# A change to a kernel

A Trainium2 kernel in raw Bass for eight cores. Each change is traced through the code before it is run; then its result is given, and at the end why.

## The inputs

From the reference program:

~~~python
D_MODEL = 2048
BATCH = 4
SEQ = 2048
DEPTH = 1
HEAD_DIM = 128
MEM_LEN = 256
ATT_GROUPS = ((128, 1), (512, 4), (2048, 16))
ATT_HEADS_PER_GROUP = 4
N_ATT_GROUPS = len(ATT_GROUPS)
ATT_WIDTH = N_ATT_GROUPS * ATT_HEADS_PER_GROUP * HEAD_DIM
ATT_OUT_WIDTH = ATT_HEADS_PER_GROUP * HEAD_DIM
ATT_BLOCK = 128
HG_HEADS = 8
HG_KEY = 128
HG_VAL = 128
HG_WIDTH = HG_HEADS * HG_KEY
HG_CHUNK = 64
N_BRANCH = 2
IN_WIDTH = 3 * ATT_WIDTH + 4 * HG_WIDTH + N_BRANCH * D_MODEL
CROSS_HEADS = 4
CROSS_WIDTH = CROSS_HEADS * HEAD_DIM
D_FF = int(math.ceil(8 * D_MODEL / 3 / 256) * 256)
RMS_EPS = 1e-6
kernel_name = "hybrid_dilated_attn_hgrn2_gated_block"
def setup_inputs(seed: int = 0) -> dict:
    key = jax.random.key(seed)
    ks = jax.random.split(key, 20)
    nrm = lambda k, shape, fan_in: jax.random.normal(k, shape, jnp.float32) * (fan_in ** -0.5)
    gain = lambda k, shape: 1.0 + 0.02 * jax.random.normal(k, shape, jnp.float32)
    return {
        "x": jax.random.normal(ks[0], (BATCH, SEQ, D_MODEL), jnp.float32),
        "mem": jax.random.normal(ks[1], (BATCH, MEM_LEN, D_MODEL), jnp.float32),
        "ln_mix_w": gain(ks[2], (DEPTH, D_MODEL)),
        "w_in": nrm(ks[3], (DEPTH, D_MODEL, IN_WIDTH), D_MODEL),
        "hg_norm_w": gain(ks[4], (DEPTH, HG_VAL)),
        "hg_lower_bounds": 0.1 * jax.random.normal(ks[5], (DEPTH + 1, HG_WIDTH), jnp.float32),
        "w_branch_a": nrm(ks[6], (DEPTH, ATT_OUT_WIDTH, D_MODEL), ATT_OUT_WIDTH),
        "w_branch_b": nrm(ks[7], (DEPTH, HG_WIDTH, D_MODEL), HG_WIDTH),
        "w_out": nrm(ks[8], (DEPTH, D_MODEL, D_MODEL), D_MODEL),
        "ln_cross_w": gain(ks[9], (DEPTH, D_MODEL)),
        "ln_mem_w": gain(ks[10], (DEPTH, D_MODEL)),
        "wq_cross": nrm(ks[11], (DEPTH, D_MODEL, CROSS_WIDTH), D_MODEL),
        "wkv_cross": nrm(ks[12], (DEPTH, D_MODEL, 2 * CROSS_WIDTH), D_MODEL),
        "wo_cross": nrm(ks[13], (DEPTH, CROSS_WIDTH, D_MODEL), CROSS_WIDTH),
        "ln_ffn_w": gain(ks[14], (DEPTH, D_MODEL)),
        "w1": nrm(ks[15], (DEPTH, D_MODEL, D_FF), D_MODEL),
        "w3": nrm(ks[16], (DEPTH, D_MODEL, D_FF), D_MODEL),
        "w2": nrm(ks[17], (DEPTH, D_FF, D_MODEL), D_FF),
        "ln_final_w": gain(ks[18], (D_MODEL,)),
    }
~~~

## The kernel

This version passes the check below. Parts that the changes do not touch are left out, as marked.

~~~python
import itertools
import numpy as np
from contextlib import ExitStack
import concourse.bass as bass
import concourse.mybir as mybir
from concourse.bass_utils import run_bass_kernel_spmd
F32 = mybir.dt.float32
BF16 = mybir.dt.bfloat16
AF = mybir.ActivationFunctionType
ALU = mybir.AluOpType
D = 2048
T = 1024
EPS = 1e-6
NW = 7
SCALE = 128.0 ** -0.5
# ... lines 16 to 28 stand in the diff
def sl(start, n, step=1):
    return slice(start, start + (n - 1) * step + 1, step)
class Plan:
    def __init__(self):
        self.steps = []
        self.bank = {}
        self.uses = [0] * 8
        self.evac = {}
        self.n_evac = 0
        self.slot = {}
# ... lines 39 to 41 left out
        self.older = {}
# ... lines 43 to 46 left out
    def step(self, *s):
        self.steps.append(s)
    def banks(self, *b):
        self.rot = [list(b), 0]
    def group(self, key, b=None, loads=(), eng=None):
# ... lines 52 to 54 left out
        self.bank[key] = (b, self.uses[b])
# ... lines 56 to 61 left out
        self.evac[key] = eng
        return key
    def load(self, name, ndma=1):
        if name in self.slot:
            return
        if self.n_slot % NW == self.held:
            self.n_slot += 1
        k = self.n_slot % NW
        self.n_slot += 1
        self.slot[name] = k
        self.ndma[name] = ndma
        self.older[name] = self.inslot[k]
        self.inslot[k] = name
        self.step("load", name)
    def build(self):
# ... lines 77 to 80 left out
        self.output()
        self.cross()
# ... lines 83 to 108 stand in the diff
    def run(self, dense):
        for _ in dense:
            pass
    def att_proj(self, u, nm, i):
        key = ("ap", u, nm, i)
        self.group(key, loads=[("aqk", u)], eng="dve" if u < 2 else "alt")
        n = pieces(u, nm)[i][1]
        for q4 in range(4):
            self.step(*key, q4)
            yield n / 512 * 4 * MM512
    def att_v(self, pg, k):
        key = ("avt", pg, k)
        self.group(key, loads=[("av", pg)], eng="dve" if pg == 0 else "alt")
        for i in range(len(v_pairs(pg % 3)[k])):
            self.step(*key, i)
            yield 16 * MM512 / 2
    def att_qk(self, u):
        for i in range(2):
            yield from self.att_proj(u, "q", i)
        for i in range(2):
            yield from self.att_proj(u, "k", i)
    def att_own_v(self, pg):
        for k in range(4):
            yield from self.att_v(pg, k)
# ... lines 133 to 159 left out
            self.step("ao", u)
        yield
# ... lines 162 to 174 stand in the diff
            for m in range(4):
                next(own)
# ... lines 177 to 191 stand in the diff
        self.load(("aqk", 8))
        self.run(self.att_qk(5))
# ... lines 194 to 212 left out
    def weave(self, dense, side, at):
        acc, n = 0.0, 0
        for c in dense:
            acc += c
            while n < len(at) and acc >= at[n]:
                next(side, None)
                n += 1
        for _ in side:
            pass
    def hg_dense(self, u):
        h, kind = divmod(u, 3)
        hp = h // 2
        def proj(nm, w):
            self.group(("hp", u, nm), BP[self.hgn % 3], loads=[("hg", hp, w)])
            self.hgn += 1
            for q4 in range(4):
                self.step("hp", u, nm, q4)
                yield 4 * MM512
        def vproj(n):
            for g in range(n // 4):
# ... lines 233 to 241 stand in the diff
                yield from proj(("f", th), "f")
            self.step("ew", u)
            yield from vproj(8)
# ... lines 245 to 348 left out
    def squares(self, nth, c, h):
# ... lines 350 to 354 left out
    def output(self):
# ... lines 356 to 363 left out
        for n, p in enumerate((1, 2, 3, 4, 5, 6, 7, 0)):
# ... lines 365 to 373 left out
            for h in range(2):
                for c in (2 * p, 2 * p + 1):
                    self.group(("wout", c, h), loads=[("wout", p)])
                    self.step("wout", c, h)
                    behind.append((c, h))
                    if len(behind) > 3:
                        self.squares(0, *behind.pop(0))
            if n in (2, 3):
                self.step("msq", n - 2)
            if n == 4:
                self.group(("mms",), 5)
                self.step("mnorm")
        self.behind = behind
    def memory(self):
        for hh in range(4):
# ... lines 389 to 395 left out
        for vb in range(2):
            for mt in range(2):
                self.group(("vc", vb, mt), loads=[("wkv", 2 + vb), ("mn", 0)], eng="act")
# ... lines 399 to 405 stand in the diff
        self.step("cs", hh, th)
    def c_pv(self, hh, th):
        self.group(("cd", hh, th), 5)
        self.group(("cn", hh, th), 4)
        self.step("cpv", hh, th)
    def cross(self):
        self.banks(0, 1, 2, 3, 4)
        self.memory()
        for i in range(2):
# ... lines 415 to 430 stand in the diff
        behind = []
        for h in range(2):
            for c in range(16):
                self.group(("wo", c, h), loads=[("wo", c // 8)])
                self.step("wo", c, h)
                behind.append((c, h))
                if len(behind) > 4:
# ... lines 438 to 443 stand in the diff
                for x in behind:
                    self.squares(1, *x)
# ... lines 446 to 458 stand in the diff
            self.c_pv(hh - 1, 1)
            yield
        self.c_pv(3, 1)
        yield
    def up(self, fb, j, th):
# ... lines 464 to 473 left out
    def down(self, fbs, c, t0, n):
        self.group(("dn", fbs[0], c, t0), loads=[("w2", fb) for fb in fbs])
# ... lines 476 to 483 stand in the diff
        self.norm_x(1, 1)
        for j in range(2):
            self.up(1, j, 0)
# ... lines 487 to 567 left out
    def tick(self, *key):
        self.n += self.by
        self.known[key] = self.n
        return self.sem, self.by
    def at(self, *key):
        return self.sem, self.known[key] if self.counted else 0
# ... lines 574 to 576 left out
    def tick(self, *key):
        return self.sems[self.plan.bank[key][0]], 1
    def at(self, *key):
        b, n = self.plan.bank[key]
        return self.sems[b], n + 1
    def before(self, *key):
        b, n = self.plan.bank[key]
        return self.sems[b], n
# ... lines 585 to 588 left out
    def wait_ge(self, sem, value):
        if value > self.seen.get(sem.name, 0):
            self.seen[sem.name] = value
            self.e.wait_ge(sem, value)
PLAN = Plan()
def build_with(known, counted):
    nc = bass.Bass("TRN2", target_bir_lowering=False)
    P = PLAN
# ... lines 597 to 599 left out
    xsub = din("xsub", [8, 128, 4096])
# ... lines 601 to 612 left out
    w1 = din("w1", [D, 5632])
    w3 = din("w3", [D, 5632])
# ... lines 615 to 624 left out
    with ExitStack() as st:
        def sb(name, shape, dt):
            return st.enter_context(nc.sbuf_tensor(name, shape, dt))
        def sem(name):
            return st.enter_context(nc.semaphore(name))
        def count(name, by=1):
            return Count(sem(name), known.setdefault(name, {}), counted, by)
        hT = sb("hT", [128, 2, 16, 1024], BF16)
        R = sb("R", [128, 16384], F32)
        wbuf = [sb("wb%d" % i, [128, 4096], BF16) for i in range(NW)]
        cf = sb("cf", [128, 1024], F32)
        cb = sb("cb", [128, 1152], BF16)
        lnc = sb("lnc", [128, 80], F32)
# ... lines 638 to 643 stand in the diff
        epsc = sb("epsc", [128, 1], F32)
        hgc = sb("hgc", [128, 24], F32)
        hdl = [sb("hdl%d" % i, [128, 16], F32) for i in range(2)]
        hgv = [sb("hgv%d" % i, [128, 8], F32) for i in range(2)]
        hU = [sb("hU%d" % i, [128, 128], F32) for i in range(2)]
        PB = [st.enter_context(nc.psum_tensor("P%d" % i, [128, 512], F32)) for i in range(8)]
        full = Banks([sem("full%d" % i) for i in range(8)], P)
        free = Banks([sem("free%d" % i) for i in range(8)], P)
        wfull = [count("wfull%d" % i, 16) for i in range(NW)]
        constant = count("constant", 16)
        constants_b = count("constants_b", 16)
        scan_full = count("scan_full", 16)
        hg_const = count("hg_const")
        st_full = [[count("st_full%d_%d" % (i, j), 16) for j in range(4)] for i in range(4)]
        front_act = count("front_act")
        front_dve = count("front_dve")
        front_pe = count("front_pe")
# ... lines 661 to 663 left out
        hg_act = count("hg_act")
# ... lines 665 to 668 left out
        mem_full = [count("mem_full%d" % i, 16) for i in range(2)]
        mem_act = count("mem_act")
        mem_dve = count("mem_dve")
# ... lines 672 to 677 stand in the diff
        x_scaled_pool = count("x_scaled_pool")
        c_rec = count("c_rec")
        y_done = [count("y_done%d" % i, 16) for i in range(4)]
        ident = cb[:, 0:128]
        ones = cb[:, 128:256]
# ... lines 683 to 691 left out
        staging = [R[:, 8192:12288], R[:, 12288:16384], Hprev[:, 0:8192].bitcast(F32), Hprev[:, 8192:16384].bitcast(F32)]
        sqb = [cf[:, i * 512:(i + 1) * 512].bitcast(BF16) for i in range(2)]
# ... lines 694 to 702 left out
        qcT = Hprev[:, 8192:12288].rearrange("p (h n) -> p h n", h=4)
# ... lines 704 to 706 left out
        sqx = [cf[:, z * 256:(z + 1) * 256].bitcast(BF16) for z in range(4)]
# ... lines 708 to 710 left out
        def hw(kc, w0, n, step=1):
# ... lines 712 to 724 left out
        def normed(n, h):
            if n == 2:
                return CHUNKS[h]
            return h * 512, 512
        def slot(u):
# ... lines 730 to 753 left out
        def loaded(load):
            return wfull[P.slot[load]].at(*load)
        def bank(*key):
            return PB[P.bank[key][0]]
# ... lines 758 to 764 stand in the diff
            return tmpf[h][:, :] if nth == 0 else tmpf[2 + h % 2][:, 0:normed(nth, h)[1]]
        def sub_buf(n):
            return n if n < 4 else 1
        def tensor_program(eng):
            pe = Engine(eng)
            def h_ready(w0, n, kc=15):
                if w0 < 1024:
                    last = 7 - w0 // 256
                else:
# ... lines 774 to 788 stand in the diff
                    key = s[:4]
                    w0, n = pieces(u, nm)[i]
                    if q4 == 0:
                        pe.wait_ge(*loaded(("aqk", u)))
                        pe.wait_ge(*free.before(*key))
# ... lines 794 to 970 left out
            def output(s):
# ... lines 972 to 974 left out
                pe.wait_ge(*loaded(load))
                pe.wait_ge(*free.before(*s))
# ... lines 977 to 980 left out
            def mean_square(s):
                nth, c, h = s[1:]
# ... lines 983 to 988 stand in the diff
                z = squares.index(s) % 4
                i = pe.e.matmul(bank(*key)[:, 0:n], ones, sqx[z][:, 0:n], start=s == first[0], stop=s == first[-1])
                i.then_inc(*(full.tick(*key) if s == first[-1] else x_ms.tick(*s[1:])))
            def memory_norm(s):
                pe.wait_ge(*free.before("mms"))
                for ch in range(2):
                    pe.wait_ge(*mem_act.at("sq", ch))
                    sq = mn()[:, ch * 2048:(ch + 1) * 2048].rearrange("p (a b) -> p a b", a=8)
# ... lines 997 to 999 left out
            def memory(s):
# ... lines 1001 to 1010 left out
                else:
# ... lines 1012 to 1014 left out
                    pe.wait_ge(*loaded(load))
# ... lines 1016 to 1018 left out
            def scaled(nth, h, kc):
# ... lines 1020 to 1034 stand in the diff
                    pe.wait_ge(*free.at("qc", hh, th))
                    for mt in range(2):
                        pe.wait_ge(*free.before("cs", hh, th, mt))
# ... lines 1038 to 1105 left out
            part = dict(norm=front, ap=attention, avt=attention, pv=attention, hp=recurrent,
                        hv=recurrent, side=recurrent, mg=merge, mo=merge, wout=output, ms=mean_square, mnorm=memory_norm, kc=memory, vc=memory,
                        qc=cross, cs=cross, cpv=cross, wo=cross, up=ffn, up0=ffn, dn=ffn)
# ... lines 1109 to 1112 left out
        def scalar_program(eng):
            act = Engine(eng)
            def evac(key, out, in_):
# ... lines 1116 to 1131 stand in the diff
                act.e.activation(out=rsb[n % 2], in_=bank("fms", n)[:, 0:256], func=AF.Ln, scale=1.0 / D, bias=epsc[:, 0:1]).then_inc(*free.tick("fms", n))
                act.wait_ge(*free.at("fms", n))
                act.e.activation(out=rsb[n % 2], in_=rsb[n % 2], func=AF.Exp, scale=-0.5).then_inc(*front_act.tick("rs", n))
# ... lines 1135 to 1164 left out
            def rms(u):
                d = slot(u)
                act.wait_ge(*free.at("ms", u))
                act.e.activation(out=d["r"], in_=tmpf[u % 2], func=AF.Ln, scale=1.0 / 128, bias=epsc[:, 0:1]).then_inc(*hg_act.tick("lnr", u))
                act.wait_ge(*hg_act.at("lnr", u))
                act.e.activation(out=d["r"], in_=d["r"], func=AF.Exp, scale=-0.5).then_inc(*hg_act.tick("r", u))
            def recurrent(s):
# ... lines 1172 to 1200 left out
                elif s[0] == "ew":
                    c0, c1 = hgc[:, h:h + 1], hgc[:, 8 + h:9 + h]
# ... lines 1203 to 1206 left out
                elif s[0] == "ew2":
# ... lines 1208 to 1210 left out
                    else:
# ... lines 1212 to 1216 left out
                        act.e.activation(out=d["B"], in_=d["A"], func=AF.Exp).then_inc(*hg_act.tick("B", u))
                        act.e.activation(out=hgv[u % 2][:], in_=hgv[u % 2][:], func=AF.Exp).then_inc(*hg_act.tick("gv", u))
                elif s[0] == "side":
                    if kind == 0:
                        if s[2] == 1:
                            evac(("klT", u, 1), d["klT"][:, 512:1024], turned(u)[:, 0:512])
                    elif s[2] == 0:
                        evac(("keT", u), d["keT"], turned(u)[:, 0:512])
# ... lines 1225 to 1232 stand in the diff
                if s[4] == 3:
                    c, th, i = s[1:4]
# ... lines 1235 to 1243 left out
            def square(group, s):
                nth, c, h = s[1:]
# ... lines 1246 to 1250 left out
                act.e.activation(out=sqx[z % 4][:, 0:n], in_=xs[:, c, t0:t0 + n], func=AF.Square).then_inc(*x_sq.tick(*s[1:]))
            def norm_x(s):
                nth, h = s[1:]
                n = normed(nth, h)[1]
                key = ("xms", nth, h)
                r = rs_of(nth, h)
# ... lines 1257 to 1263 stand in the diff
            def output(s):
                square(s, ("ms", 0, s[1], s[2]))
            def memory_square(s):
                ch = s[1]
                old = P.older[("mn", 0)]
                act.wait_ge(*full.at(*P.final[old]))
                act.wait_ge(*mem_full[ch].at("mem"))
                act.e.activation(out=mn()[:, ch * 2048:(ch + 1) * 2048], in_=mem_f(ch), func=AF.Square).then_inc(*mem_act.tick("sq", ch))
# ... lines 1272 to 1277 left out
            def memory(s):
                if s[0] == "kc":
                    evac(s, kcT[:, s[1], :], bank(*s)[:, 0:256])
                else:
# ... lines 1282 to 1291 stand in the diff
                    for mt in range(2):
                        key = ("cs", hh, th, mt)
# ... lines 1294 to 1309 left out
            def ffn(s):
                if s[0] in ("up", "ups"):
                    fb, j, th = s[1:]
                    par = silu_buf[s]
                    act.wait_ge(*full.at("up", fb, j, th, 1))
                    if s in silu_older:
                        act.wait_ge(*free.at("up", *silu_older[s][1:], 3))
                    act.e.activation(out=tmpf[par], in_=bank("up", fb, j, th, 1)[:, :], func=AF.Silu).then_inc(*free.tick("up", fb, j, th, 1))
                elif len(s[1]) == 4:
# ... lines 1319 to 1325 stand in the diff
            def start():
                act.wait_ge(*hg_const.at("diff"))
                act.e.activation(out=hgl[:, 0:8], in_=hgl[:, 0:8], func=AF.Exp).then_inc(*front_act.tick("hgl"))
            start()
            part = dict(norm=front, ap=attention, avt=attention, arec=attention, hp=recurrent, hv=recurrent, ew=recurrent,
                        ew2=recurrent, side=recurrent, rms=recurrent, mg=merge, nx=norm_x, wout=output, msq=memory_square, mnorm=memory_norm, kc=memory, vc=memory,
                        qc=cross, cs=cross, cpv=cross, wo=cross, up=ffn, ups=ffn, dn=ffn)
# ... lines 1333 to 1339 left out
        def vector_program(eng):
            dve = Engine(eng)
            def evac(key, out, in_):
                dve.wait_ge(*full.at(*key))
                dve.e.tensor_copy(out=out, in_=in_).then_inc(*free.tick(*key))
# ... lines 1345 to 1403 left out
            def rms(u):
                d = slot(u)
                dve.wait_ge(*hg_act.at("r", u))
                dve.e.scalar_tensor_tensor(out=d["on"], in0=bank("o", u)[:, :], scalar=hgnw[:, 0:1], in1=d["r"], op0=ALU.mult, op1=ALU.mult).then_inc(*free.tick("o", u))
            def recurrent(s):
# ... lines 1409 to 1460 left out
                elif s[0] == "side":
                    U = hU[h % 2]
                    if kind == 0 and s[2] == 0:
                        if u >= 3:
                            dve.wait_ge(*full.at("kv0", u - 3))
                        evac(("klT", u, 0), d["klT"][:, 0:512], turned(u)[:, 0:512])
# ... lines 1467 to 1472 stand in the diff
                                            in1=MBLK.rearrange("p (a b) -> p a b", a=1).broadcast_to([128, 4, 128]), op=ALU.mult).then_inc(*free.tick("sc", u))
                    elif s[2] == 1:
                        gv = hgv[u % 2]
                        dve.wait_ge(*hg_act.at("gv", u))
# ... lines 1477 to 1504 left out
            def add_x(key, c, t0, n):
# ... lines 1506 to 1508 left out
                dve.e.tensor_tensor(out=xt, in0=xt, in1=bank(*key)[:, 0:n], op=ALU.add).then_inc(*free.tick(*key))
            def output(s):
                add_x(s, s[1], s[2] * 512, 512)
            def memory_norm(s):
                dve.wait_ge(*mem_act.at("rs"))
                m = mn().rearrange("p (a b) -> p a b", a=16)
                for kc in range(16):
                    dve.e.scalar_tensor_tensor(out=m[:, kc, :], in0=mem_f(kc // 8)[:, (kc % 8) * 256:(kc % 8 + 1) * 256], scalar=lnc[:, 32 + kc:33 + kc],
# ... lines 1517 to 1523 stand in the diff
                if nth == 0:
                    dve.wait_ge(*merged.at(15, 1))
                elif nth == 1:
                    dve.wait_ge(*full.at("qc", 3, h))
                ln = 16 * (1, 3, 4)[nth] + kc
                out = xs[:, kc, t0:t0 + n] if nth == 2 else hT[:, 1, kc, t0:t0 + n]
                dve.e.scalar_tensor_tensor(out=out, in0=xs[:, kc, t0:t0 + n], scalar=lnc[:, ln:ln + 1], in1=rs_of(nth, h),
# ... lines 1531 to 1539 stand in the diff
                    dve.wait_ge(*c_rec.at(hh, th))
                    dve.e.tensor_tensor(out=ocT[:, hh, th * 512:(th + 1) * 512], in0=PB[4][:, :], in1=c_rd[(th * 4 + hh) % 4], op=ALU.mult).then_inc(*free.tick("cn", hh, th))
                else:
                    add_x(s, s[1], s[2] * 512, 512)
            def ffn(s):
                if s[0] in ("up", "ups"):
                    fb, j, th = s[1:]
                    dve.wait_ge(*full.at("up", fb, j, th, 3))
# ... lines 1548 to 1552 left out
                    dve.e.tensor_tensor(out=uT[fb % 4][:, j, th * 512:(th + 1) * 512], in0=bank("up", fb, j, th, 3)[:, :], in1=tmpf[silu_buf[s]],
                                        op=ALU.mult).then_inc(*free.tick("up", fb, j, th, 3))
# ... lines 1555 to 1564 left out
        def pool_program(eng):
            pool = Engine(eng)
            def fetch(load):
# ... lines 1568 to 1570 left out
                    pool.wait_ge(*mem_dve.at("mn", 15))
# ... lines 1572 to 1580 stand in the diff
                if nm == "aqk":
# ... lines 1582 to 1603 left out
            def mask(s):
# ... lines 1605 to 1610 stand in the diff
                else:
# ... lines 1612 to 1614 left out
            def rms(u):
                h, kind = divmod(u, 3)
                d = slot(u)
                pool.wait_ge(*free.at("o", u))
                pool.wait_ge(*free.at("hp", u, "g"))
                pool.e.tensor_tensor(out=o_hgT[:, h, (kind - 1) * 512:kind * 512], in0=d["on"], in1=d["GS"], op=ALU.mult).then_inc(*hg_pool.tick("oh", u))
            def recurrent(s):
# ... lines 1622 to 1637 stand in the diff
                    pool.wait_ge(*free.at("mo", c, th, i))
                if c == 0 and th == 0:
                    pool.wait_ge(*full.at("hv", 21, 1))
                pool.e.tensor_tensor(out=hT[:, 0, c, th * 512:(th + 1) * 512], in0=tmpf[2 * (1 - th)], in1=tmpf[2 * (1 - th) + 1], op=ALU.add).then_inc(*merged.tick(c, th))
            def square(s):
                c, h = s[1:]
                z = squares.index(("ms", 1, c, h))
                pool.wait_ge(*free.at(*s))
# ... lines 1646 to 1651 stand in the diff
                pool.wait_ge(*x_rs.at(nth, h))
                pool.wait_ge(*x_weighted.at(h, kc))
# ... lines 1654 to 1670 stand in the diff
        def sync_program(eng):
            sp = Engine(eng)
            sp.e.dma_start(out=lnc[:], in_=lnw).then_inc(*constant.tick("lnc"))
            sp.e.dma_start(out=hgnw[:], in_=hg_nw).then_inc(*constant.tick("hgnw"))
            sp.e.dma_start(out=hgl[:], in_=hg_lb).then_inc(*constant.tick("last"))
# ... lines 1676 to 1688 stand in the diff
                    i = s[1][1]
                    old = P.older[s[1]]
                    sp.wait_ge(*full.at(*P.final[old]))
                    sp.e.dma_start(out=mem_f(i), in_=memt[:, i * 2048:(i + 1) * 2048]).then_inc(*mem_full[i].tick("mem"))
                elif s[0] == "xload":
                    t = s[1]
                    if t in (1, 2, 3, 4):
                        sp.wait_ge(*hg_pool.at("oh", 23))
                        if t in (1, 2):
                            sp.wait_ge(*free.at("mo", 1, 1, 1))
                    else:
                        sp.wait_ge(*full.at("mo", 15, 1, 1))
                        if t == 0:
                            sp.wait_ge(*free.at("mo", 15, 1, 1))
                    sp.e.dma_start(out=R[:, t * 2048:(t + 1) * 2048], in_=xt[:, t * 2048:(t + 1) * 2048]).then_inc(*x_full[t].tick(t))
                elif s[0] == "nx" and s[1] == 2:
# ... lines 1705 to 1713 stand in the diff
                sp.wait_ge(*y_done[k % 4].at(k))
        block = st.enter_context(nc.Block())
# ... lines 1716 to 1798 left out
~~~

## The check

Each version is built for the chip and then run in the instruction-level simulator with its race detector on. The run must end, and the outputs must be finite and agree with the reference within bounds. A version can fail by a data race, a semaphore race, a deadlock, NaN or inf, wrong values, a read of memory that it has not written, or a refusal by the build. The simulator fills memory that was never written with NaN and refuses most reads of bytes that still belong to an earlier tile. The race detector takes semaphore waits and drains, with what follows from them, as order. Queue order serves between TensorE's matmuls and transposes, except in the row-tile case below; on another engine it does not order a compute instruction's write after an earlier compute instruction's read, whatever the distance. It also counts as data races, when nothing orders them, two engines on one PSUM bank and 32-partition quadrant, reads included; two matmuls from different row tiles of one tiling mode into one bank and quadrant; and two Pool instructions in which different Q7 cores both read or both write the same 16 partitions, the cores being counted from each operand's start partition. A wait on an engine's compute instruction covers its earlier compute instructions. Most reads of SBUF or PSUM bytes last written under another tensor's name are refused, padding included.

## Change 1, to the kernel above

~~~diff
--- before.py
+++ after.py
@@ -16,13 +16,15 @@
 MM512 = 0.22
 FROM = (896, 512, 0)
 CHUNKS = ((0, 512), (512, 256), (768, 256))
+BY_POOL = (1, 4, 6, 9, 11, 13)
 SIDE_AT = (1.4, 3.2, 5.0, 6.8, 10.6, 12.6, 14.2)
 HG_COL = {"f": 5632, "i": 6656, "q": 4608, "g": 7680}
-HG_AT = {0: (4.4, 6.1, 7.0, 13.0), 1: (5.2, 5.25, 6.1, 7.9), 2: (6.1, 7.9, 13.2)}
-TAIL_AT = (4.6, 5.4, 6.2, 7.8, 13.2, 18.6, 18.6)
+HG_AT = {0: (0.9, 5.2, 7.0, 13.1), 1: (0.9, 7.0, 7.9, 9.7), 2: (6.1, 7.9, 13.1)}
+TAIL_AT = (0.8, 0.85, 6.1, 9.7, 15.8, 20.2, 20.2)
 BA, BKV, BOS = 3, (5, 6), (7, 2)
 BP = (0, 1, 4)
-X_FIRST = {("av", 0): 0, ("aqk", 1): 0, ("aqk", 2): 2, ("av", 1): 3, ("aqk", 3): 3, ("aqk", 4): 4}
+X_FIRST = {("aqk", 0): (0, 1), ("aqk", 2): (3, 1), ("av", 1): (4, 3)}
+FRONT_AT = {1: (3.6, 4.6, 5.6, 6.6, 6.7, 6.8, 6.9, 7.0), 2: (0.4, 1.5, 2.6, 3.7, 3.8, 3.9, 4.0, 4.1), 3: (0.4, 1.5, 2.6, 3.7, 3.8, 3.9, 4.0, 4.1)}
 SB = (3, 4)
 NU = 24
 NFB = 22
@@ -83,26 +85,28 @@
         self.ffn()
     def front(self):
         self.load(("aqk", 0))
+        self.load(("aqk", 1))
         self.load(("av", 0))
-        self.load(("aqk", 1))
         self.load(("aqk", 2))
         self.load(("av", 1))
         self.load(("aqk", 3))
         self.load(("aqk", 4))
         self.run(self.norm(0))
         self.banks(0, 1, 2, 3, 4, 5, 6)
-        for n in range(4):
-            for nm in "qk":
-                self.run(self.att_proj(0, nm, n))
-            if n < 3:
-                self.run(self.norm(n + 1))
-            self.run(self.att_v(0, n))
-            for nm in "qk":
-                self.run(self.att_proj(1, nm, n))
+        def block(n):
+            for u in range(2):
+                for nm in "qk":
+                    yield from self.att_proj(u, nm, n)
+            yield from self.att_v(0, n)
+        self.run(block(0))
+        self.run(self.norm(1))
+        for n in range(1, 4):
+            self.weave(block(n), self.norm(n + 1), FRONT_AT[n])
     def norm(self, n):
         self.group(("fms", n), 7)
-        self.step("norm", n)
-        yield
+        for ch in range(4):
+            self.step("norm", n, ch)
+            yield
         for ch in range(4):
             self.step("nsc", n, ch)
             yield
@@ -162,13 +166,14 @@
     def attention(self):
         self.sc = 0
         self.banks(0, 1, 2)
-        self.weave(self.att_qk(2), self.norm(4), (2.0, 2.1, 5.0, 7.0, 9.0))
+        self.weave(self.att_qk(2), self.norm(5), (5.0, 6.2, 7.4, 8.6, 8.7, 9.6, 10.5, 11.4))
         self.run(self.att_former(0))
         self.run(self.att_former(1))
         self.load(("av", 2))
         self.load(("aqk", 5))
         first = self.att_side(0)
-        self.weave(self.att_own_v(1), itertools.chain(itertools.islice(first, 4), self.norm(5)), (1.0, 2.8, 4.6, 6.4, 8.0, 8.1, 9.6, 10.6, 11.6))
+        self.weave(self.att_own_v(1), itertools.chain(itertools.islice(first, 4), self.norm(6)),
+                   (1.0, 2.8, 4.6, 6.4, 7.0, 8.2, 9.4, 10.6, 10.7, 11.5, 12.3, 13.1))
         self.load(("aqk", 6))
         def mixed(u, rest, n):
             own = self.att_side(u)
@@ -177,15 +182,20 @@
                 yield
             for _ in rest:
                 yield
-            yield from self.norm(n)
+            norm = self.norm(n)
+            for ch in range(4):
+                next(norm)
+                yield
             yield from own
-        self.weave(self.att_qk(3), mixed(1, first, 6), (1.0, 2.8, 4.6, 6.4, 7.0, 8.8, 9.6, 9.7, 9.8, 10.5, 11.4, 12.3, 12.4, 13.3, 14.0))
+            yield from norm
+        self.weave(self.att_qk(3), mixed(1, first, 7),
+                   (1.0, 2.8, 4.6, 6.4, 7.0, 8.6, 8.7, 8.8, 9.9, 11.0, 12.0, 12.1, 13.6, 13.7, 13.8, 13.9, 14.0, 14.05))
         self.load(("av", 3))
         self.load(("aqk", 7))
         def formers(*us):
             for u in us:
                 yield from self.att_former(u)
-        self.weave(formers(2, 3), self.norm(7), (4.0, 4.1, 7.0, 9.0, 10.0))
+        self.run(formers(2, 3))
         self.banks(0, 1, 2, 7)
         self.weave(self.att_own_v(2), self.att_side(2), SIDE_AT)
         self.weave(self.att_qk(4), self.att_side(3), SIDE_AT)
@@ -233,9 +243,9 @@
                 self.group(("hv", u, g), BP[self.hgn % 3], loads=[("hg", hp, "i")])
                 self.hgn += 1
                 for i in range(4):
+                    if g * 4 + i + 1 == n:
+                        self.step("ew2", u)
                     self.step("hv", u, g, i)
-                    if g * 4 + i + 1 == n - 2:
-                        self.step("ew2", u)
                     yield 4 * MM512
         if kind == 0:
             for th in range(2):
@@ -399,7 +409,9 @@
                 self.step("vc", vb, mt)
     def q_proj(self, hh, th):
         self.group(("qc", hh, th), loads=[("wq", hh // 2)])
-        self.step("qc", hh, th)
+        for q4 in range(4):
+            self.step("qc", hh, th, q4)
+            yield 4 * MM512
     def c_score(self, hh, th):
         for mt in range(2):
             self.group(("cs", hh, th, mt), 2 + mt)
@@ -415,16 +427,17 @@
             self.load(("wo", i))
         self.load(("w1", 0))
         self.load(("w3", 0))
+        self.load(("w1", 1))
+        self.load(("w3", 1))
         for hh in range(4):
-            self.q_proj(hh, 0)
+            self.run(self.q_proj(hh, 0))
         self.banks(0, 1)
-        for hh in range(4):
-            self.q_proj(hh, 1)
-            self.c_score(hh, 0)
-            if hh:
-                self.c_pv(hh - 1, 0)
+        def second():
+            for hh in range(4):
+                yield from self.q_proj(hh, 1)
+        self.weave(second(), self.c_first(), (0.9, 3.6, 4.5, 6.2, 7.1, 8.9, 9.8, 12.4, 13.3))
         side = self.c_second()
-        next(side)
+        scaled_by = 0
         self.banks(0, 1)
         for h in range(2):
             self.group(("xms", 1, h), 6 + h)
@@ -438,6 +451,9 @@
                     self.squares(1, *behind.pop(0))
                 if h == 0 and c % 2:
                     next(side, None)
+                if h == 1 and c % 2 and c > 4:
+                    self.step("xsc", 1, 0, scaled_by)
+                    scaled_by += 1
             if h == 0:
                 for x in side:
                     pass
@@ -446,13 +462,22 @@
                 behind = []
                 self.banks(0, 1, 2, 3, 4, 5)
                 self.step("nx", 1, 0)
-        for c in range(16):
+        for c in range(scaled_by, 16):
             self.step("xsc", 1, 0, c)
         self.behind = behind
-    def c_second(self):
-        self.c_score(0, 1)
+    def c_first(self):
+        self.c_score(0, 0)
+        yield
+        for hh in range(1, 4):
+            self.c_score(hh, 0)
+            yield
+            self.c_pv(hh - 1, 0)
+            yield
         self.c_pv(3, 0)
         yield
+        self.c_score(0, 1)
+        yield
+    def c_second(self):
         for hh in range(1, 4):
             self.c_score(hh, 1)
             yield
@@ -476,8 +501,6 @@
         self.step("dn", fbs, c, t0, n)
     def ffn(self):
         self.banks(0, 1, 2, 3, 4, 5)
-        self.load(("w1", 1))
-        self.load(("w3", 1))
         self.up_first(0)
         for x in self.behind:
             self.squares(1, *x)
@@ -638,6 +661,7 @@
         kcT = sb("kcT", [128, 4, 256], BF16)
         vc = sb("vc", [128, 2, 512], BF16)
         tmp4 = sb("tmp4", [128, 2048], F32)
+        sqs = sb("sqs", [128, 2, 512], BF16)
         tmpf = [tmp4[:, i * 512:(i + 1) * 512] for i in range(4)]
         hgnw = sb("hgnw", [128, 1], F32)
         hgl = sb("hgl", [128, 16], F32)
@@ -672,6 +696,7 @@
         x_sq = count("x_sq")
         x_sq_pool = count("x_sq_pool")
         x_weighted = count("x_weighted")
+        sq_sum = count("sq_sum")
         x_ms = count("x_ms")
         x_rs = count("x_rs")
         x_scaled = count("x_scaled")
@@ -758,7 +783,12 @@
         squares = [s for s in P.steps if s[0] == "ms"]
         def by_pool(s):
             return s[1] == 1 and s[2] % 2 == 1
+        def added(s):
+            return s[1] == 0 or (s[1] == 2 and s[3] == 0)
         def sq_free(engine, s):
+            if added(s):
+                engine.wait_ge(*sq_sum.at(s[1], max(s[2], 1), s[3]))
+                return
             first = [x for x in squares if x[1] == s[1] and x[3] == s[3]]
             engine.wait_ge(*(full.at("xms", s[1], s[3]) if s == first[-1] else x_ms.at(*s[1:])))
         def rs_of(nth, h):
@@ -774,15 +804,15 @@
                     last = (w0 - 1024 + n - 1) // 256
                 pe.wait_ge(*front_dve.at("h", last, kc))
             def front(s):
-                n = s[1]
-                pe.wait_ge(*constants_b.at("cb"))
-                pe.wait_ge(*free.before("fms", n))
-                for ch in range(4):
-                    pe.wait_ge(*front_act.at("sq", n, ch))
-                    sq = sqb[ch % 2].rearrange("p (a b) -> p a b", a=4)
-                    for j in range(4):
-                        i = pe.e.matmul(bank("fms", n)[:, 0:256], ones, sq[:, j, :], start=ch + j == 0, stop=ch + j == 6)
-                    i.then_inc(*(front_pe.tick("sq", n, ch) if ch < 3 else full.tick("fms", n)))
+                n, ch = s[1:]
+                if ch == 0:
+                    pe.wait_ge(*constants_b.at("cb"))
+                    pe.wait_ge(*free.before("fms", n))
+                pe.wait_ge(*front_act.at("sq", n, ch))
+                sq = sqb[ch % 2].rearrange("p (a b) -> p a b", a=4)
+                for j in range(4):
+                    i = pe.e.matmul(bank("fms", n)[:, 0:256], ones, sq[:, j, :], start=ch + j == 0, stop=ch + j == 6)
+                i.then_inc(*(front_pe.tick("sq", n, ch) if ch < 3 else full.tick("fms", n)))
             def attention(s):
                 if s[0] == "ap":
                     u, nm, i, q4 = s[1:]
@@ -983,6 +1013,12 @@
                 t0, n = normed(nth, h)
                 first = [x for x in P.steps if x[0] == "ms" and x[1] == nth and x[3] == h]
                 key = ("xms", nth, h)
+                if added(s):
+                    if c == 15:
+                        pe.wait_ge(*free.before(*key))
+                        pe.wait_ge(*sq_sum.at(nth, 15, h))
+                        pe.e.matmul(bank(*key)[:, 0:n], ones, sqs[:, h, 0:n], start=True, stop=True).then_inc(*full.tick(*key))
+                    return
                 if s == first[0]:
                     pe.wait_ge(*free.before(*key))
                 pe.wait_ge(*(x_sq_pool if by_pool(s) else x_sq).at(*s[1:]))
@@ -1020,15 +1056,18 @@
                 pe.wait_ge(*x_scaled.at(nth, h, kc))
             def cross(s):
                 if s[0] == "qc":
-                    hh, th = s[1:]
+                    hh, th, q4 = s[1:]
+                    key = s[:3]
                     load = ("wq", hh // 2)
                     w = wview(load, 16, 256)
-                    pe.wait_ge(*loaded(load))
-                    pe.wait_ge(*free.before(*s))
-                    for kc in range(16):
+                    if q4 == 0:
+                        pe.wait_ge(*loaded(load))
+                        pe.wait_ge(*free.before(*key))
+                    for kc in range(q4 * 4, q4 * 4 + 4):
                         scaled(0, th, kc)
-                        i = pe.e.matmul(bank(*s)[:, :], w[:, kc, (hh % 2) * 128:(hh % 2 + 1) * 128], hT[:, 1, kc, th * 512:(th + 1) * 512], start=kc == 0, stop=kc == 15)
-                    i.then_inc(*full.tick(*s))
+                        i = pe.e.matmul(bank(*key)[:, :], w[:, kc, (hh % 2) * 128:(hh % 2 + 1) * 128], hT[:, 1, kc, th * 512:(th + 1) * 512], start=kc == 0, stop=kc == 15)
+                    if q4 == 3:
+                        i.then_inc(*full.tick(*key))
                 elif s[0] == "cs":
                     hh, th = s[1:]
                     pe.wait_ge(*free.at("kc", hh))
@@ -1116,16 +1155,16 @@
                 act.wait_ge(*full.at(*key))
                 act.e.copy(out=out, in_=in_).then_inc(*free.tick(*key))
             def front(s):
-                n = s[1]
+                n, ch = s[1:]
                 buf = sub_buf(n)
-                for ch in range(4):
-                    act.wait_ge(*st_full[buf][ch].at(n))
-                    if n or ch > 1:
-                        if ch > 1:
-                            act.wait_ge(*front_pe.at("sq", n, ch - 2))
-                        else:
-                            act.wait_ge(*(front_pe.at("sq", n - 1, 2) if ch == 0 else full.at("fms", n - 1)))
-                    act.e.activation(out=sqb[ch % 2], in_=staging[buf][:, ch * 1024:(ch + 1) * 1024], func=AF.Square).then_inc(*front_act.tick("sq", n, ch))
+                act.wait_ge(*st_full[buf][ch].at(n))
+                if ch > 1:
+                    act.wait_ge(*front_pe.at("sq", n, ch - 2))
+                elif n:
+                    act.wait_ge(*(front_pe.at("sq", n - 1, 2) if ch == 0 else full.at("fms", n - 1)))
+                act.e.activation(out=sqb[ch % 2], in_=staging[buf][:, ch * 1024:(ch + 1) * 1024], func=AF.Square).then_inc(*front_act.tick("sq", n, ch))
+                if ch < 3:
+                    return
                 act.wait_ge(*full.at("fms", n))
                 if n >= 2:
                     act.wait_ge(*front_dve.at("h", n - 2, 15))
@@ -1225,8 +1264,6 @@
                     elif s[2] == 2:
                         act.wait_ge(*full.at("o", u))
                         act.e.activation(out=d["keT"], in_=bank("o", u)[:, :], func=AF.Square).then_inc(*hg_act.tick("o2", u))
-                    elif s[2] == 3:
-                        evac(("ms", u), tmpf[u % 2], PB[BA][:, :])
                 elif s[0] == "rms":
                     rms(u)
             def merge(s):
@@ -1257,7 +1294,7 @@
                 act.wait_ge(*full.at(*key))
                 if nth == 2 and h == 2:
                     act.wait_ge(*x_scaled.at(2, 0, 15))
-                    act.wait_ge(*x_scaled_pool.at(2, 0, 14))
+                    act.wait_ge(*x_scaled_pool.at(2, 0, BY_POOL[-1]))
                 act.e.activation(out=r, in_=bank(*key)[:, 0:n], func=AF.Ln, scale=1.0 / D, bias=epsc[:, 0:1]).then_inc(*free.tick(*key))
                 act.wait_ge(*free.at(*key))
                 act.e.activation(out=r, in_=r, func=AF.Exp, scale=-0.5).then_inc(*x_rs.tick(nth, h))
@@ -1282,10 +1319,10 @@
                     evac(s, vc[:, s[2], s[1] * 256:(s[1] + 1) * 256], bank(*s)[:, 0:256])
             def cross(s):
                 if s[0] == "qc":
-                    hh, th = s[1:]
-                    if th == 0:
+                    hh, th, q4 = s[1:]
+                    if th == 0 and q4 == 3:
                         act.wait_ge(*full.at("wout", 1, 1))
-                        evac(s, qcT[:, hh, 0:512], bank(*s)[:, :])
+                        evac(s[:3], qcT[:, hh, 0:512], bank(*s[:3])[:, :])
                 elif s[0] == "cs":
                     hh, th = s[1:]
                     n = th * 4 + hh
@@ -1319,7 +1356,7 @@
                     fbs, c, t0, n = s[1:]
                     k = [x[0] for x in CHUNKS].index(t0)
                     square(("dn", fbs[0], c, t0), ("ms", 2, c, k))
-                    if c % 3 == 2:
+                    if c in BY_POOL:
                         x = xs[:, c, t0:t0 + n]
                         act.wait_ge(*x_sq.at(2, c, k))
                         act.e.activation(out=x, in_=x, func=AF.Copy, scale=lnc[:, 64 + c:65 + c]).then_inc(*x_weighted.tick(k, c))
@@ -1467,6 +1504,11 @@
                     elif kind == 0:
                         if s[2] == 2:
                             evac(("kv0", u), U[:], PB[BA][:, 0:128])
+                    elif s[2] == 3:
+                        older = u - 2 if (u - 2) % 3 else u - 4
+                        if older > 0:
+                            dve.wait_ge(*hg_act.at("lnr", older))
+                        evac(("ms", u), tmpf[u % 2], PB[BA][:, :])
                     elif s[2] == 0:
                         dve.wait_ge(*full.at("sc", u))
                         dve.e.tensor_tensor(out=d["aT"].rearrange("p (a b) -> p a b", a=4), in0=PB[BA][:, :].rearrange("p (a b) -> p a b", a=4),
@@ -1517,7 +1559,7 @@
                                                in1=tmpf[2][:, 0:256], op0=ALU.mult, op1=ALU.mult).then_inc(*mem_dve.tick("mn", kc))
             def scale_x(s):
                 nth, h, kc = s[1:]
-                if nth == 2 and kc % 3 == 2:
+                if nth == 2 and kc in BY_POOL:
                     return
                 t0, n = normed(nth, h)
                 dve.wait_ge(*x_rs.at(nth, h))
@@ -1531,9 +1573,9 @@
                                            op0=ALU.mult, op1=ALU.mult).then_inc(*x_scaled.tick(nth, h, kc))
             def cross(s):
                 if s[0] == "qc":
-                    hh, th = s[1:]
-                    if th == 1:
-                        evac(s, qcT[:, hh, 512:1024], bank(*s)[:, :])
+                    hh, th, q4 = s[1:]
+                    if th == 1 and q4 == 3:
+                        evac(s[:3], qcT[:, hh, 512:1024], bank(*s[:3])[:, :])
                 elif s[0] == "cpv":
                     hh, th = s[1:]
                     dve.wait_ge(*full.at("cn", hh, th))
@@ -1572,9 +1614,8 @@
                 elif old is not None:
                     pool.wait_ge(*full.at(*P.final[old]))
                 if load in X_FIRST:
-                    n = X_FIRST[load]
-                    for ch in range(4):
-                        pool.wait_ge(*st_full[sub_buf(n)][ch].at(n))
+                    n, ch = X_FIRST[load]
+                    pool.wait_ge(*st_full[sub_buf(n)][ch].at(n))
                 nm = load[0]
                 def get(dst, src):
                     pool.e.dma_start(out=dst, in_=src).then_inc(*wfull[k].tick(*load))
@@ -1605,6 +1646,7 @@
                 u, m = s[1:]
                 g = (u % 6) // 2
                 e = EB[u % 2][:, m * 512:(m + 1) * 512]
+                pool.wait_ge(*constants_b.at("cb"))
                 pool.wait_ge(*free.at(*s))
                 if g == 1 or (g == 0 and m == 3):
                     pool.e.tensor_tensor(out=e, in0=e, in1=M_ABAF, op=ALU.mult).then_inc(*e_mask.tick(u, m))
@@ -1622,16 +1664,16 @@
                 u = s[1]
                 if s[0] == "rms":
                     rms(u)
-                elif s[0] == "ew":
-                    if u >= 2 and (u - 2) % 3:
-                        rms(u - 2)
-                elif u % 3:
+                    return
+                if u % 3:
                     d = slot(u)
                     pool.wait_ge(*hg_act.at("C", u))
                     pool.wait_ge(*hg_dve.at("K", u))
                     if u >= 3:
                         pool.wait_ge(*free.at("o", u - 3))
                     pool.e.tensor_tensor(out=d["ke"], in0=d["K"], in1=d["C"], op=ALU.mult).then_inc(*hg_pool.tick("ke", u))
+                if u >= 2 and (u - 2) % 3:
+                    rms(u - 2)
             def merge(s):
                 c, th = s[1:]
                 for i in range(2):
@@ -1646,6 +1688,23 @@
                 sq_free(pool, squares[z - 4])
                 x = xs[:, c, h * 512:(h + 1) * 512]
                 pool.e.tensor_tensor(out=sqx[z % 4], in0=x, in1=x, op=ALU.mult).then_inc(*x_sq_pool.tick(1, c, h))
+            def add_square(s):
+                nth, c, h = s[1:]
+                n = normed(nth, h)[1]
+                if c == 0:
+                    return
+                if nth == 2 and c == 1:
+                    for j in range(2):
+                        for th in range(2):
+                            pool.wait_ge(*free.at("up", NFB - 1, j, th, 3))
+                pool.wait_ge(*x_sq.at(*s[1:]))
+                z = squares.index(s)
+                y = squares.index(("ms", nth, c - 1, h))
+                if c > 1:
+                    pool.wait_ge(*sq_sum.at(nth, c - 1, h))
+                acc = rs_of(nth, h)
+                pool.e.tensor_tensor(out=sqs[:, h, 0:n] if c == 15 else acc, in0=sqx[y % 4][:, 0:n] if c == 1 else acc, in1=sqx[z % 4][:, 0:n],
+                                     op=ALU.add).then_inc(*sq_sum.tick(nth, c, h))
             def scale_x(s):
                 nth, h, kc = s[1:]
                 t0, n = normed(nth, h)
@@ -1654,17 +1713,18 @@
                 x = xs[:, kc, t0:t0 + n]
                 pool.e.tensor_tensor(out=x, in0=x, in1=rs_of(nth, h), op=ALU.mult).then_inc(*x_scaled_pool.tick(nth, h, kc))
             pool.e.dma_start(out=cb[:], in_=cstb).then_inc(*constants_b.tick("cb"))
-            pool.wait_ge(*constants_b.at("cb"))
             for s in P.steps:
                 if s[0] == "load" and s[1][0] not in ("mem", "mn"):
                     fetch(s[1])
+                elif s[0] == "ms" and len(s) == 4 and added(s):
+                    add_square(s)
                 elif s[0] == "wo" and by_pool(("ms", 1, s[1], s[2])):
                     square(s)
-                elif s[0] == "xsc" and s[1] == 2 and s[3] % 3 == 2:
+                elif s[0] == "xsc" and s[1] == 2 and s[3] in BY_POOL:
                     scale_x(s)
                 elif s[0] == "as":
                     mask(s)
-                elif s[0] in ("ew", "ew2", "rms"):
+                elif s[0] in ("ew2", "rms"):
                     recurrent(s)
                 elif s[0] == "mo":
                     merge(s)
@@ -1676,13 +1736,16 @@
             n_y = 0
             for s in P.steps:
                 if s[0] == "norm":
-                    n = s[1]
+                    n, ch = s[1:]
                     buf = sub_buf(n)
-                    for ch in range(4):
-                        if n >= 4:
-                            sp.wait_ge(*front_dve.at("h", 1 if n == 4 else n - 1, ch * 4 + 3))
-                        sp.e.dma_start(out=staging[buf][:, ch * 1024:(ch + 1) * 1024], in_=xsub[n][:, ch * 1024:(ch + 1) * 1024]).then_inc(*st_full[buf][ch].tick(n))
-                    if n == 7:
+                    if n == 1 and ch == 0:
+                        sp.wait_ge(*wfull[P.slot[("aqk", 1)]].at("aqk", 1))
+                    elif n in (2, 3) and ch == 0:
+                        sp.wait_ge(*st_full[buf - 1][1].at(n - 1))
+                    elif n >= 4:
+                        sp.wait_ge(*front_dve.at("h", 1 if n == 4 else n - 1, ch * 4 + 3))
+                    sp.e.dma_start(out=staging[buf][:, ch * 1024:(ch + 1) * 1024], in_=xsub[n][:, ch * 1024:(ch + 1) * 1024]).then_inc(*st_full[buf][ch].tick(n))
+                    if n == 7 and ch == 3:
                         sp.wait_ge(*full.at("fms", 7))
                         sp.e.dma_start(out=cf[:], in_=cst).then_inc(*scan_full.tick("cf"))
                 elif s[0] == "load" and s[1][0] == "mem":
@@ -1705,9 +1768,8 @@
                     k = s[2]
                     t0, n = CHUNKS[k]
                     for c0 in range(0, 16, 4):
-                        last = c0 + 3
-                        sp.wait_ge(*x_scaled.at(2, k, last if last % 3 != 2 else last - 1))
-                        sp.wait_ge(*x_scaled_pool.at(2, k, max(c for c in range(2, 16, 3) if c <= last)))
+                        sp.wait_ge(*x_scaled.at(2, k, max(c for c in range(c0, c0 + 4) if c not in BY_POOL)))
+                        sp.wait_ge(*x_scaled_pool.at(2, k, max(c for c in range(c0, c0 + 4) if c in BY_POOL)))
                         sp.e.dma_start(out=y_v[:, c0:c0 + 4, t0:t0 + n], in_=xs[:, c0:c0 + 4, t0:t0 + n]).then_inc(*y_done[n_y % 4].tick(n_y))
                         n_y += 1
             for k in range(n_y - 4, n_y):
~~~

### Trace

1. Hunks in order.
- Constants: `BY_POOL`, new `HG_AT`, `TAIL_AT` and `FRONT_AT`; `X_FIRST` becomes (n, ch) pairs.
- `front`, `norm`: `norm` has four steps per n, woven one block earlier; bank 7, `sqb`, `st_full`.
- `attention`: norms shifted to 5, 6, 7; `formers` run alone.
- `vproj`: "ew2" is stepped before the last hv piece.
- `q_proj`, `cross`, `c_first`, `c_second`: q projection in quarters; `w1`/`w3` 1 loaded earlier; some "xsc" steps woven.
- New tensor `sqs` [128, 2, 512] BF16 and new semaphore `sq_sum`.
- `added`, `sq_free`, `mean_square`, `add_square`: squares of nth 0, and of nth 2 chunk 0, are summed on Pool and multiplied by ones once.
- ("ms", u) evacuation moves from ACT to DVE; Pool `rms(u - 2)` moves from "ew" to "ew2"; the `cb` wait moves into `mask`.
- SP: per-chunk staging loads with new waits; the y stores use `BY_POOL`.

2. Front DMA order. Can Pool and SP block each other? Pool fetches aqk 0 after `st_full[0][1].at(0)`, and SP issues those loads without a wait for n = 0. Pool then fetches aqk 1 and av 0, which have no entry in `X_FIRST`. SP at n = 1 waits for aqk 1, which Pool has already issued. Pool stops at aqk 2 until staging 3 chunk 1, and SP reaches that through n = 2 (`st_full[1][1].at(1)`) and n = 3 (`st_full[2][1].at(2)`). The av 1 fetch needs (4, 3), whose loads wait on `front_dve.at("h", 1, ...)`. Those come from norm 1, and block 0 before it uses only aqk 0, aqk 1 and av 0, all fetched earlier. There is no cycle.

3. `sqb` reuse in the chunked front. For n = 1 ch = 0, ACT waits `front_pe.at("sq", 0, 2)`; for ch = 1 it waits `full.at("fms", 0)`; for ch = 2 it waits ("sq", 1, 0). Each covers the last matmul that read that half. For n = 0 ch 0 and 1 nothing earlier is stated to use it. Bank 7's accumulation starts at ch + j == 0 and stops at 6, and the interleaved projections use banks 0 to 6, so no zero region is shared. Norm 7 is finished before `self.banks(0, 1, 2, 7)`.

4. DVE evacuation of ("ms", u) into `tmpf[u % 2]`. Does the older reader finish first? The last tile of the same parity with kind not 0 is u - 2, or u - 4 when u - 2 is a multiple of 3. u = 4 gives 2, and u = 5 gives 1. The wait on `hg_act.at("lnr", older)` covers ACT's read of that tmpf. For u = 1 and 2 `older` is negative and there is no wait, with no older reader of this kind. ACT still waits `free.at("ms", u)` before reading.

5. `rms(u - 2)` at "ew2" on Pool: u = 3 gives rms(1), u = 4 gives rms(2), u = 5 skips. No u is lost compared with the old condition, which was the same test at "ew". The DVE and ACT calls stand in lines left out.

6. `q_proj` quarters: `key = s[:3]` names the bank, the first quarter waits, and the last ticks `full`. ACT and DVE evacuate only at q4 == 3. `start=kc == 0` occurs once in the group, so the accumulation is unchanged.

7. Summed squares, nth 0. In which order do the "ms" steps of nth 0 arrive? `for n, p in enumerate((1, 2, 3, 4, 5, 6, 7, 0))` with `for c in (2 * p, 2 * p + 1)` appends to `behind`, and `self.squares(0, *behind.pop(0))` takes them first in, first out. So p = 1 gives (2,0), (3,0), (2,1), (3,1); a middle trip, p = 4, gives 8 and 9; the last, p = 0, gives (0,0), (1,0), (0,1), (1,1). Columns 0 and 1 come after column 15. The body of `squares` is left out, but it is handed one (c, h) at a time in this order. The order of xloads agrees: t = 0 is the one that waits for `("mo", 15, 1, 1)` to be freed.

8. Pool walks `P.steps` and calls `add_square` for `s[0] == "ms" and len(s) == 4 and added(s)`; `added` is true for s[1] == 0. The first call should therefore be ("ms", 0, 2, 0). It is not c == 0, so it does not return. It waits `x_sq.at(0, 2, 0)`, which ACT's square provides. Then, since c > 1:
`pool.wait_ge(*sq_sum.at(nth, c - 1, h))`
with c - 1 = 1. Which instruction ticks sq_sum (0, 1, 0)? Only `add_square`'s own tensor_tensor, `.then_inc(*sq_sum.tick(nth, c, h))`, for the step ("ms", 0, 1, 0), later in the same Pool program.

9. What value is awaited? `Count.tick` numbers by program order. Columns 2 to 15 for two h are 28 ticks, and c = 0 returns without a tick, so (0, 1, 0) is number 29. The semaphore stands at 0 when Pool waits for 29. No other printed code ticks `sq_sum`. Pool runs its own program in order, so the later instruction cannot pass the wait. Can the builder's first, uncounted pass soften this? `at` returns 0 only when not counted; the counted build uses the known 29.

10. Who else stops? ACT's square of the fifth and later entries goes through `sq_free` (its caller's lines are left out), which waits on `sq_sum` as well. PE waits `sq_sum.at(nth, 15, h)` when its step is c == 15. Pool's following weight fetches are stuck too. Nothing releases Pool.

11. Remaining places. For nth 2 chunk 0, the down loop's lines are left out, so its column order is not settled here. `BY_POOL` has a member in each group of four: 1; 4 and 6; 9 and 11; 13. So the `max` in the y store is never over nothing, and for c0 = 0 it gives 3 and 1. `sqs` adds 2048 bytes per partition. The add reads and writes SBUF only, so no PSUM operand bars it from Pool.

12. Weighing. Nothing found in the front or the recurrent part breaks before the output stage. The Pool wait at column 2 of the output is on its own later increment, independent of schedule. The forecast is a hang in the output phase, with the only reservation that `squares` itself is not printed and might emit its steps in another order.

Verdict before the run: it deadlocks (chance of passing: 5 in 100).

### Result

The version deadlocked.

~~~text
DeadlockException: Deadlock detected!
simulate(): machine quiescent with 5 timeline(s) still parked — deadlock:
  Core 0: PL waits for an instruction of its own.
  Core 0: PL is stuck at I-20097 (EventSemaphore, just before kernel.py:1706): sq_sum (Sem168) is 0 and must be >= 29. PL I-20098 (TensorTensor, kernel.py:1706) would add 1, but comes 1 instruction after this wait, on the same engine; 44 more instructions would add to it.
  Core 0: SP is stuck at I-20509 (EventSemaphore, just before kernel.py:1773): x_scaled (Sem171) is 0 and must be >= 67. DVE I-18544 (TensorScalarPtr, kernel.py:1572) would add 1, but comes 55 instructions after I-18489, where DVE is stuck; 93 more instructions would add to it.
  Core 0: ACT is stuck at I-16177 (EventSemaphore, just before kernel.py:1288): sq_sum (Sem168) is 0 and must be >= 1. PL I-20098 (TensorTensor, kernel.py:1706) would add 1, but comes 1 instruction after I-20097, where PL is stuck; 44 more instructions would add to it.
  Core 0: PE is stuck at I-9179 (EventSemaphore, just before kernel.py:1009): wfull2 (Sem118) is 160 and must be >= 176. PL I-20100 (DMACopy, kernel.py:1621) would add 16, but comes 3 instructions after I-20097, where PL is stuck; 11 more instructions would add to it.
  Core 0: DVE is stuck at I-18489 (EventSemaphore, just before kernel.py:1551): full1 (Sem101) is 80 and must be >= 81. PE I-9196 (Matmult, kernel.py:1009) would add 1, but comes 17 instructions after I-9179, where PE is stuck; 86 more instructions would add to it.
~~~

## Trying a fix

Steps 7 to 10 found it: PL waits for `sq_sum` 29, the later tick of (0, 1, 0), because `output` visits columns 2 to 15 before 0 and 1. ACT's `sq_free` and PE's fetch follow. The repair must take first, previous and last from step order, in `add_square`, `sq_free` and `mean_square` alike.

~~~diff
--- before.py
+++ after.py
@@ -786,7 +786,10 @@
         def added(s):
             return s[1] == 0 or (s[1] == 2 and s[3] == 0)
+        def sum_order(s):
+            return [x for x in squares if x[1] == s[1] and x[3] == s[3]]
         def sq_free(engine, s):
             if added(s):
-                engine.wait_ge(*sq_sum.at(s[1], max(s[2], 1), s[3]))
+                order = sum_order(s)
+                engine.wait_ge(*sq_sum.at(*order[max(order.index(s), 1)][1:]))
                 return
             first = [x for x in squares if x[1] == s[1] and x[3] == s[3]]
@@ -1015,7 +1018,7 @@
                 key = ("xms", nth, h)
                 if added(s):
-                    if c == 15:
+                    if s == first[-1]:
                         pe.wait_ge(*free.before(*key))
-                        pe.wait_ge(*sq_sum.at(nth, 15, h))
+                        pe.wait_ge(*sq_sum.at(*s[1:]))
                         pe.e.matmul(bank(*key)[:, 0:n], ones, sqs[:, h, 0:n], start=True, stop=True).then_inc(*full.tick(*key))
                     return
@@ -1692,7 +1695,11 @@
                 nth, c, h = s[1:]
                 n = normed(nth, h)[1]
-                if c == 0:
+                order = sum_order(s)
+                k = order.index(s)
+                if k == 0:
                     return
-                if nth == 2 and c == 1:
+                if nth == 0 and k == 1:
+                    pool.wait_ge(*merged.at(15, 1))
+                if nth == 2 and k == 1:
                     for j in range(2):
                         for th in range(2):
@@ -1700,9 +1707,9 @@
                 pool.wait_ge(*x_sq.at(*s[1:]))
                 z = squares.index(s)
-                y = squares.index(("ms", nth, c - 1, h))
-                if c > 1:
-                    pool.wait_ge(*sq_sum.at(nth, c - 1, h))
+                y = squares.index(order[k - 1])
+                if k > 1:
+                    pool.wait_ge(*sq_sum.at(*order[k - 1][1:]))
                 acc = rs_of(nth, h)
-                pool.e.tensor_tensor(out=sqs[:, h, 0:n] if c == 15 else acc, in0=sqx[y % 4][:, 0:n] if c == 1 else acc, in1=sqx[z % 4][:, 0:n],
+                pool.e.tensor_tensor(out=sqs[:, h, 0:n] if s == order[-1] else acc, in0=sqx[y % 4][:, 0:n] if k == 1 else acc, in1=sqx[z % 4][:, 0:n],
                                      op=ALU.add).then_inc(*sq_sum.tick(nth, c, h))
             def scale_x(s):
~~~

Each Pool wait now names the previous tick of its own chain, and every square has one addition that frees its buffer. The total stays 45 increments. The first sum writes `tmpf[h]`, which the last merge read, so it waits for `merged.at(15, 1)`; that is likely stepped before the output. The unprinted bodies of `squares` and `memory`, and faults after the output stage that the hang hid, are the main risks. A pass is more likely than not. Chance of passing: 70 in 100.

The patched version deadlocked.

~~~text
DeadlockException: Deadlock detected!
simulate(): machine quiescent with 5 timeline(s) still parked — deadlock:
  Core 0: PL waits for DVE, DVE waits for ACT, ACT waits for PL.
  Core 0: PL is stuck at I-20128 (EventSemaphore, just before kernel.py:1624): mem_dve (Sem164) is 0 and must be >= 16. DVE I-18497 (TensorScalarPtr, kernel.py:1561) would add 1, but comes 1 instruction after I-18496, where DVE is stuck; 15 more instructions would add to it.
  Core 0: DVE is stuck at I-18496 (EventSemaphore, just before kernel.py:1561): mem_act (Sem163) is 2 and must be >= 3. ACT I-16229 (Activation, kernel.py:1317) would add 1, but comes 11 instructions after I-16218, where ACT is stuck.
[cut]
~~~

### A second try, on top of the first

The first fault is gone: PL is no longer stuck on `sq_sum` before DVE starts memory norm. Another, which it hid, shows. PL stands in `fetch` at `mem_dve` 16, `mem_dve.at("mn", 15)`; DVE waits for `mem_act` 3, ACT's root; ACT stands 11 instructions before that. The message is cut there; likely ACT is at the second square of trip n == 4, (11, 0), whose `sq_free` waits for the sum of (9, 0). PL is to add that only after the fetch, likely issued at the start of that trip, while `mnorm` is stepped at its end. The change's sums made ACT depend on Pool, which set this off. The root must precede squares that need later sums. Its inputs are complete after the second `msq`, at n == 3, so `mnorm` belongs there; the fetch and its needed wait stay.

~~~diff
--- before.py
+++ after.py
@@ -391,5 +391,5 @@
             if n in (2, 3):
                 self.step("msq", n - 2)
-            if n == 4:
+            if n == 3:
                 self.group(("mms",), 5)
                 self.step("mnorm")
~~~

At the end of trip n == 3 both memory squares precede `mnorm` on ACT, and its matmuls, root and scaling need no sum that stands behind the blocked fetch. DVE can then reach `mem_dve` 16 and release PL. Bank 5 keeps its `free.before` order, and no space or count changes. The fetch's place rests on an instruction count, and the memory stage, cross attention and last norm have not yet run with the sums, so the odds are only somewhat better than even. Chance of passing: 64 in 100.

The patched version passed the check.

The pass bears out sums chained by step order and `mnorm` at n == 3. That is a cure, and it gives up the old place of `mnorm`, one trip later. The stuck square and the fetch's place were guessed at left-out lines. No run tested `merged.at(15, 1)` alone, or ran on a chip. "PE's fetch" is Pool's, and "every square has one addition" fails for nth 1 and for chunks 1 and 2 of nth 2, which wait on `x_ms` or `full`.

## Why change 1 failed

The first rule is from the code: a running sum that one in-order engine makes step by step must take its first, previous and last member from the order in which the steps come. Before the change, PE did so with `s == first[0]` and `s == first[-1]`, and ACT's squares of nth 0 waited for PE's matmuls, not for Pool. Position also decides which sum goes to `sqs`: the failing code made column 15 final before columns 0 and 1 (that wrong sum was not run).

A second rule shows in the second run: a program that runs in order must not be made to feed another one from behind a wait that the other can satisfy only after it has been fed. Pool's fetch waits for `mem_dve.at("mn", 15)`, DVE's scaling waits for `mem_act.at("rs")`, and before the second try ACT came to that root only after squares whose buffers Pool was to free, likely behind that fetch. While PE alone read and freed the squares of nth 0, Pool could stand in that fetch without holding ACT.

A chip would hang on the first fault too: the Trainium skill's PSUM page gives GpSimd a strict FIFO queue.

The trace in hindsight. Steps 7 to 9 decided the first hang, and they hold. Step 1's "woven one block earlier" holds only for norms 4 to 7: norms 2 and 3 stay in blocks 1 and 2, and norm 1, once in the middle of block 0, now follows it. Step 10's "fifth" square is borne out by ACT waiting for 1, the tick of column 2, half 0, though the caller's lines are left out. The reservation in steps 7 and 12 about the body of `squares` is settled by the first message: the order is as read. Step 11 left the column order of nth 2 open, and the pass does not settle it, since the patched version goes by position. The trace did not mention that column 15 was taken as the last to be summed. It also missed the second cycle: step 10 saw that ACT now waits for Pool, but asked only what the first wait holds up, not which of Pool's other waits need ACT.

To carry over. When a change chains accumulation steps by index (`c - 1`, `c == 0`, `c == 15`), compare the indices with the order in which the loop emits the steps, and check that each wait on the same engine names an earlier increment. When the change makes one engine wait for another, follow that other engine's earlier waits back to the first.
